# Rework of the stage hand-over: transposes spread over separate PSUM banks, start-up order of warm-up matmuls and first weight split, and simpler ordering of the low-part subtractions

A Trainium2 kernel in Tile, reviewed for correctness before it was run.

## The reference

~~~python
import math
import jax, jax.numpy as jnp
from jax import lax
import numpy as np
D_MODEL = 1024
BATCH = 1
SEQ = 256
DEPTH = 2
ATT_HEADS = 8
ATT_HEAD_DIM = 64
ATT_WIDTH = ATT_HEADS * ATT_HEAD_DIM
POOL_GROUPS = 4
POOL_GROUP_DIM = 64
POOL_WIDTH = POOL_GROUPS * POOL_GROUP_DIM
POOL_WINDOWS = (2, 4, 8, 16)
HGRN_HEADS = 4
HGRN_KEY_DIM = 64
HGRN_VAL_DIM = 64
HGRN_WIDTH = HGRN_HEADS * HGRN_KEY_DIM
MIX_WIDTH = ATT_WIDTH + POOL_WIDTH + HGRN_HEADS * HGRN_VAL_DIM
DILATED_GROUPS = ((128, 1), (512, 4), (2048, 16))
NUM_BUCKETS = 32
MAX_DISTANCE = 1024
HGRN_CHUNK = 64
D_FF = 2816
IN_SPLITS = (ATT_WIDTH, ATT_WIDTH, ATT_WIDTH, POOL_WIDTH,
             HGRN_WIDTH, HGRN_HEADS * HGRN_VAL_DIM, HGRN_WIDTH, HGRN_WIDTH,
             HGRN_HEADS * HGRN_VAL_DIM)
IN_COLS = sum(IN_SPLITS)
EPS = 1e-6
NEG = -1e30
kernel_name = "hybrid_dilated_pool_hgrn2_encoder"
def rmsnorm(x, g):
    xf = x.astype(jnp.float32)
    return xf * lax.rsqrt(jnp.mean(xf * xf, axis=-1, keepdims=True) + EPS) * g.astype(jnp.float32)
def swiglu(h, w_gate, w_up, w_down):
    return (jax.nn.silu(h @ w_gate) * (h @ w_up)) @ w_down
def t5_bucket(rel):
    half = NUM_BUCKETS // 2
    max_exact = half // 2
    base = jnp.where(rel > 0, half, 0)
    n = jnp.abs(rel)
    nf = jnp.maximum(n, 1).astype(jnp.float32)
    large = max_exact + (jnp.log(nf / max_exact) / math.log(MAX_DISTANCE / max_exact)
                         * (half - max_exact)).astype(jnp.int32)
    large = jnp.minimum(large, half - 1)
    return base + jnp.where(n < max_exact, n, large)
def group_bias(table, side, dil):
    qi = jnp.arange(side)[:, None]
    ki = jnp.arange(3 * side)[None, :]
    rel = (ki - side - qi) * dil
    return table[t5_bucket(rel)].astype(jnp.float32).transpose(2, 0, 1)
def dilated_group(q, k, v, bias, side, dil):
    B, H, S, hd = q.shape
    W = side
    L = S // dil
    nb = -(-L // W)
    Lp = nb * W
    def sub(t):
        return t.reshape(B, H, L, dil, hd).transpose(0, 1, 3, 2, 4)
    qb = jnp.pad(sub(q), ((0, 0), (0, 0), (0, 0), (0, Lp - L), (0, 0))).reshape(B, H, dil, nb, W, hd)
    def band(t):
        tp = jnp.pad(sub(t), ((0, 0), (0, 0), (0, 0), (W, Lp - L + W), (0, 0)))
        return jnp.concatenate(
            [tp[:, :, :, j * W:j * W + Lp, :].reshape(B, H, dil, nb, W, hd) for j in range(3)], axis=-2)
    kb, vb = band(k), band(v)
    s = jnp.einsum('bhrnqd,bhrnkd->bhrnqk', qb, kb) * (hd ** -0.5) + bias[:, None, None]
    qi = jnp.arange(W)[:, None]
    ki = jnp.arange(3 * W)[None, :]
    rel = ki - W - qi
    lk = jnp.arange(nb)[:, None, None] * W + ki[None] - W
    valid = (jnp.abs(rel) <= W)[None] & (lk >= 0) & (lk < L)
    s = jnp.where(valid, s, NEG)
    m = jnp.max(s, axis=-1, keepdims=True)
    p = jnp.exp(s - m)
    l = jnp.sum(p, axis=-1)
    o = jnp.einsum('bhrnqk,bhrnkd->bhrnqd', p, vb) / l[..., None]
    o = o.reshape(B, H, dil, Lp, hd)[:, :, :, :L].transpose(0, 1, 3, 2, 4).reshape(B, H, S, hd)
    m = m[..., 0].reshape(B, H, dil, Lp)[..., :L].transpose(0, 1, 3, 2).reshape(B, H, S)
    l = l.reshape(B, H, dil, Lp)[..., :L].transpose(0, 1, 3, 2).reshape(B, H, S)
    return o, m, l
def dilated_attention(zq, zk, zv, q_gain, k_gain, biases):
    B, S, _ = zq.shape
    shp = (B, S, ATT_HEADS, ATT_HEAD_DIM)
    q = rmsnorm(zq.reshape(shp), q_gain).transpose(0, 2, 1, 3)
    k = rmsnorm(zk.reshape(shp), k_gain).transpose(0, 2, 1, 3)
    v = zv.reshape(shp).astype(jnp.float32).transpose(0, 2, 1, 3)
    outs, ms, ls = [], [], []
    for (win, dil), bias in zip(DILATED_GROUPS, biases):
        o, m, l = dilated_group(q, k, v, bias, (win // 2) // dil, dil)
        outs.append(o); ms.append(m); ls.append(l)
    ms = jnp.stack(ms); ls = jnp.stack(ls); outs = jnp.stack(outs)
    wts = ls * jnp.exp(ms - jnp.max(ms, axis=0, keepdims=True))
    o = jnp.sum(wts[..., None] * outs, axis=0) / jnp.sum(wts, axis=0)[..., None]
    return o.transpose(0, 2, 1, 3).reshape(B, S, ATT_WIDTH)
def pool_mixer(u, w_pool, scale):
    B, S, _ = u.shape
    pos = jnp.arange(S)
    outs = []
    for gi, win in enumerate(POOL_WINDOWS):
        ug = u[..., gi * POOL_GROUP_DIM:(gi + 1) * POOL_GROUP_DIM].astype(jnp.float32)
        cs = jnp.concatenate([jnp.zeros((B, 1, POOL_GROUP_DIM), jnp.float32), jnp.cumsum(ug, axis=1)], axis=1)
        lo = jnp.clip(pos - win // 2, 0, S)
        hi = jnp.clip(pos + win - win // 2, 0, S)
        mean = (cs[:, hi] - cs[:, lo]) / (hi - lo).astype(jnp.float32)[None, :, None]
        outs.append(jnp.einsum('bsc,cd->bsd', mean - ug, w_pool[gi]))
    return jnp.concatenate(outs, axis=-1) * scale
def hgrn2_bidirectional(hq, hi, hf_fwd, hf_bwd, hgate, lb_fwd, lb_bwd, out_gain):
    B, S, _ = hq.shape
    C = HGRN_CHUNK
    N = S // C
    f32 = jnp.float32
    def gates(fl, lb):
        fl = fl.astype(f32)
        log_f = jnp.logaddexp(jnp.log(lb), jnp.log1p(-lb) + jax.nn.log_sigmoid(fl))
        k = (1.0 - lb) * jax.nn.sigmoid(-fl)
        return log_f, k
    g_f, k_f = gates(hf_fwd, lb_fwd)
    g_b, k_b = gates(hf_bwd, lb_bwd)
    flip = lambda t: jnp.flip(t, axis=1)
    qf, vf = hq.astype(f32), hi.astype(f32)
    def heads(t, d):
        return t.reshape(2, B, S, HGRN_HEADS, d).transpose(0, 1, 3, 2, 4)
    Q = heads(jnp.stack([qf, flip(qf)]), HGRN_KEY_DIM)
    V = heads(jnp.stack([vf, flip(vf)]), HGRN_VAL_DIM)
    G = heads(jnp.stack([g_f, flip(g_b)]), HGRN_KEY_DIM)
    K = heads(jnp.stack([k_f, flip(k_b)]), HGRN_KEY_DIM)
    def chunks(t):
        return jnp.moveaxis(t.reshape(t.shape[:3] + (N, C, t.shape[-1])), 3, 0)
    tri = jnp.tril(jnp.ones((C, C), dtype=bool))[:, :, None]
    def step(state, inp):
        qc, kc, vc, gc = inp
        b = jnp.cumsum(gc, axis=-2)
        o_inter = jnp.einsum('...tk,...kv->...tv', qc * jnp.exp(b), state)
        diff = b[..., :, None, :] - b[..., None, :, :]
        decay = jnp.exp(jnp.where(tri, diff, -jnp.inf))
        att = jnp.einsum('...tk,...sk,...tsk->...ts', qc, kc, decay)
        o_intra = jnp.einsum('...ts,...sv->...tv', att, vc)
        b_last = b[..., -1:, :]
        new_state = (jnp.swapaxes(jnp.exp(b_last), -1, -2) * state
                     + jnp.einsum('...sk,...sv->...kv', kc * jnp.exp(b_last - b), vc))
        return new_state, o_inter + o_intra
    s0 = jnp.zeros((2, B, HGRN_HEADS, HGRN_KEY_DIM, HGRN_VAL_DIM), f32)
    _, O = lax.scan(step, s0, (chunks(Q), chunks(K), chunks(V), chunks(G)))
    O = jnp.moveaxis(O, 0, 3).reshape(2, B, HGRN_HEADS, S, HGRN_VAL_DIM).transpose(0, 1, 3, 2, 4)
    o = O[0] + flip(O[1])
    o = rmsnorm(o, out_gain) * jax.nn.silu(hgate.astype(f32).reshape(B, S, HGRN_HEADS, HGRN_VAL_DIM))
    return o.reshape(B, S, HGRN_HEADS * HGRN_VAL_DIM)
def setup_inputs(seed: int = 0) -> dict:
    key = jax.random.key(seed)
    ks = jax.random.split(key, 20)
    nrm = lambda k, shape, sc: jax.random.normal(k, shape, jnp.float32) * sc
    return {
        "x": nrm(ks[0], (BATCH, SEQ, D_MODEL), 1.0),
        "ffn1_norm": 1.0 + nrm(ks[1], (DEPTH, D_MODEL), 0.1),
        "ffn1_w_gate": nrm(ks[2], (DEPTH, D_MODEL, D_FF), D_MODEL ** -0.5),
        "ffn1_w_up": nrm(ks[3], (DEPTH, D_MODEL, D_FF), D_MODEL ** -0.5),
        "ffn1_w_down": nrm(ks[4], (DEPTH, D_FF, D_MODEL), D_FF ** -0.5),
        "mix_norm": 1.0 + nrm(ks[5], (DEPTH, D_MODEL), 0.1),
        "w_in": nrm(ks[6], (DEPTH, D_MODEL, IN_COLS), D_MODEL ** -0.5),
        "q_norm": 1.0 + nrm(ks[7], (DEPTH, ATT_HEADS, ATT_HEAD_DIM), 0.1),
        "k_norm": 1.0 + nrm(ks[8], (DEPTH, ATT_HEADS, ATT_HEAD_DIM), 0.1),
        "rel_bias": nrm(ks[9], (NUM_BUCKETS, ATT_HEADS), 0.5),
        "pool_w": nrm(ks[10], (DEPTH, POOL_GROUPS, POOL_GROUP_DIM, POOL_GROUP_DIM), POOL_GROUP_DIM ** -0.5),
        "pool_scale": 1.0 + nrm(ks[11], (DEPTH, POOL_WIDTH), 0.1),
        "hgrn_lb_logits": nrm(ks[12], (2, DEPTH, HGRN_WIDTH), 1.0),
        "hgrn_norm": 1.0 + nrm(ks[13], (DEPTH, HGRN_VAL_DIM), 0.1),
        "w_out": nrm(ks[14], (DEPTH, MIX_WIDTH, D_MODEL), MIX_WIDTH ** -0.5),
        "ffn2_norm": 1.0 + nrm(ks[15], (DEPTH, D_MODEL), 0.1),
        "ffn2_w_gate": nrm(ks[16], (DEPTH, D_MODEL, D_FF), D_MODEL ** -0.5),
        "ffn2_w_up": nrm(ks[17], (DEPTH, D_MODEL, D_FF), D_MODEL ** -0.5),
        "ffn2_w_down": nrm(ks[18], (DEPTH, D_FF, D_MODEL), D_FF ** -0.5),
    }
def reference(x, ffn1_norm, ffn1_w_gate, ffn1_w_up, ffn1_w_down, mix_norm, w_in,
              q_norm, k_norm, rel_bias, pool_w, pool_scale, hgrn_lb_logits, hgrn_norm,
              w_out, ffn2_norm, ffn2_w_gate, ffn2_w_up, ffn2_w_down):
    in_dtype = x.dtype
    h_res = x.astype(jnp.float32)
    biases = [group_bias(rel_bias, (win // 2) // dil, dil) for win, dil in DILATED_GROUPS]
    lb_cum = jnp.cumsum(jax.nn.softmax(hgrn_lb_logits.astype(jnp.float32), axis=1), axis=1)
    lb_all = lb_cum - lb_cum[:, :1]
    split_idx = [int(v) for v in np.cumsum(IN_SPLITS)[:-1]]
    for l in range(DEPTH):
        h_res = h_res + 0.5 * swiglu(rmsnorm(h_res, ffn1_norm[l]), ffn1_w_gate[l], ffn1_w_up[l], ffn1_w_down[l])
        z = rmsnorm(h_res, mix_norm[l]) @ w_in[l]
        zq, zk, zv, zp, hq, hi, hff, hfb, hg = jnp.split(z, split_idx, axis=-1)
        y_att = dilated_attention(zq, zk, zv, q_norm[l], k_norm[l], biases)
        y_pool = pool_mixer(zp, pool_w[l], pool_scale[l])
        y_rec = hgrn2_bidirectional(hq, hi, hff, hfb, hg, lb_all[0, l], lb_all[1, l], hgrn_norm[l])
        h_res = h_res + jnp.concatenate([y_att, y_pool, y_rec], axis=-1) @ w_out[l]
        h_res = h_res + 0.5 * swiglu(rmsnorm(h_res, ffn2_norm[l]), ffn2_w_gate[l], ffn2_w_up[l], ffn2_w_down[l])
    return h_res.astype(in_dtype)
_drawn_inputs = setup_inputs
def setup_inputs(seed=0):
    import zlib
    import numpy as np
    out = dict(_drawn_inputs(seed))
    spreads = {}
    factors = {'q_norm': 4.349, 'k_norm': 4.621}
    for name, (base, spread) in spreads.items():
        noise = np.random.default_rng([zlib.crc32(name.encode()), seed]).standard_normal(out[name].shape)
        drawn = base * np.exp(spread * noise) if base else spread * noise
        out[name] = __import__('jax').numpy.asarray(drawn.astype(out[name].dtype))
    for name, factor in factors.items():
        out[name] = (out[name] * factor).astype(out[name].dtype)
    return out
~~~

## The kernel before

This version passed the check below.

Parts that the change does not touch are left out, as marked.

~~~python
from contextlib import ExitStack, nullcontext
import numpy as np
import concourse.bass as bass
import concourse.tile as tile
from concourse import mybir
F32 = mybir.dt.float32
F32R = mybir.dt.float32r
U8 = mybir.dt.uint8
AF = mybir.ActivationFunctionType
ALU = mybir.AluOpType
PSUM = bass.MemoryType.PSUM
DRAM = bass.MemoryType.DRAM
P = 128
D = 1024
T = 256
KC = D // P
DFF = 2816
NB = DFF // 256
DEPTH = 2
EPS = 1e-6
NEG = -1e30
LEVELS = (1, 2, 4, 8, 16)
C_GAIN = 0
C_QG = 48
C_KG = 56
C_PS = 64
C_HN = 68
C_LB = 70
C_PW = 78
N_PRM = C_PW + 512
K_ID = 0
K_BO = 128
N_CST = 256
HALF = 1024
IN_NAMES = ("hq", "q", "k", "zh", "hg", "v")
OUT_NAMES = ("pool", "rec", "a0", "a1")
WIDE = ("q", "k", "zh", "v")
IN_STEPS = [(nm, c) for nm in IN_NAMES for c in range(4 if nm in WIDE else 2)]
ORDER = (
# ... lines 40 to 52 left out
LOOK = 4
FIRST = 400
T2 = 16
FFN_HALVES = 6 * NB
IN_HALVES = 24
OUT_HALVES = 8
N_HALVES = DEPTH * (2 * FFN_HALVES + IN_HALVES + OUT_HALVES)
class Trunk:
    def __init__(self, ctx, tc, x_in, wall, prm_in, rel_in, cst_in, cst2_in, msk_in, band_in, y_out):
# ... lines 62 to 64 left out
        pool = lambda name, bufs=1, **k: ctx.enter_context(tc.tile_pool(name=name, bufs=bufs, **k))
        self.cp = pool("const")
        self.stg = pool("stage", 4)
        self.whl = pool("whl", LOOK + 1)
        self.xp = pool("xp")
        self.wk = pool("wk", 2)
        self.mx = pool("mx")
        self.pg = pool("pg", 4, space=PSUM)
        self.py = pool("py", 4, space=PSUM)
        self.dr = pool("dr", space=DRAM)
        self.stage_t, self.split_t = {}, {}
# ... lines 76 to 79 left out
        self.pins = [None, None]
        self.held = None
        self.look = LOOK
        self.x = self.cp.tile([P, 2, D], F32, name="x")
        self.prm = self.cp.tile([P, N_PRM], F32, name="prm")
        self.cst = self.cp.tile([P, N_CST], F32, name="cst")
        self.msk = self.cp.tile([P, 2 * len(LEVELS), 64], U8, name="msk")
        self.ones = self.cp.tile([P, P], F32, name="ones")
        self.bias = self.cp.tile([P, 2, 8, T], F32, name="bias")
        self.lbc = self.cp.tile([P, 3, 4], F32, name="lbc")
        self.band = self.cp.tile([P, 4, 2, T], F32, name="band")
        self.qgs = self.cp.tile([P, 8], F32, name="qgs")
        xr = x_in.rearrange("p (t d) -> p t d", t=2)
        self.ident = self.cst[:, K_ID:K_ID + P]
        nc.scalar.dma_start(self.ident, cst_in[:, K_ID:K_ID + P])
        nc.scalar.dma_start(self.prm[:, 0:C_PW], prm_in[:, 0:C_PW])
        w0 = self.stage_t[0] = self.stg.tile([P, HALF], F32, tag="stage", name="stage")
        self.n_dma = 1
        for dh in range(2):
# ... lines 99 to 101 left out
            if dh == 0:
                for j in range(2):
                    q = slice(j * HALF // 2, (j + 1) * HALF // 2)
                    nc.sync.dma_start(w0[:, q], wall[0][:, q])
        self.feed_dma(2)
        self.prm_in, self.cst_in = prm_in, cst_in
        self.bones = self.cp.tile([P, P], F32R, name="bones")
        cols = self.cp.tile([P, 4], F32, name="cols")
        self.eps, self.one = (cols[:, n:n + 1] for n in range(2))
        nc.vector.memset(self.eps, EPS)
        nc.vector.memset(self.one, 1.0)
        nc.vector.memset(self.ones, 1.0)
        self.rel_in, self.cst2_in, self.msk_in, self.band_in = rel_in, cst2_in, msk_in, band_in
    def feed_dma(self, upto):
        nc = self.nc
        while self.n_dma <= min(upto, N_HALVES - 1):
            t = self.stg.tile([P, HALF], F32, tag="stage", name="stage")
            nc.sync.dma_start(t, self.wall[self.n_dma])
            self.stage_t[self.n_dma] = t
            self.n_dma += 1
    def feed_split(self, upto):
        while self.n_split <= min(upto, N_HALVES - 1):
            self.split_part(self.n_split, 0, HALF)
            self.n_split += 1
    def split_part(self, i, c0, c1):
        nc = self.nc
        self.feed_dma(i)
        if c0 == 0:
            self.split_t[i] = (self.whl.tile([P, HALF], F32R, tag="hi", name="whi"),
                               self.whl.tile([P, HALF], F32R, tag="lo", name="wlo"))
        (hi, lo), st, s = self.split_t[i], self.stage_t[i], slice(c0, c1)
        nc.scalar.activation(hi[:, s], st[:, s], AF.Copy)
        low = lambda: nc.vector.tensor_tensor(lo[:, s], st[:, s], hi[:, s].bitcast(F32), op=ALU.subtract)
        if self.held is None:
            low()
        else:
            self.held.append(low)
    def ahead(self, i):
        self.feed_dma(i + LOOK + 4)
        self.feed_split(i + self.look)
    def mm3(self, out, wh, wl, ah, al, start, stop):
        nc = self.nc
        nc.tensor.matmul(out, lhsT=wh, rhs=ah, start=start, stop=False, skip_group_check=True)
        nc.tensor.matmul(out, lhsT=wh, rhs=al, start=False, stop=False, skip_group_check=True)
        nc.tensor.matmul(out, lhsT=wl, rhs=ah, start=False, stop=stop, skip_group_check=True)
    def mm3t(self, out, ah, al, wh, wl, start, stop):
        nc = self.nc
        nc.tensor.matmul(out, lhsT=ah, rhs=wh, start=start, stop=False, skip_group_check=True)
        nc.tensor.matmul(out, lhsT=ah, rhs=wl, start=False, stop=False, skip_group_check=True)
        nc.tensor.matmul(out, lhsT=al, rhs=wh, start=False, stop=stop, skip_group_check=True)
    def half(self, i, n):
        hi, lo = self.split_t[i]
        v = lambda t: t.rearrange("p (k c) -> p k c", k=n)
        return v(hi), v(lo)
    def late_turn(self):
        if self.pending is not None:
            self.pending()
            self.pending = None
            self.look = min(self.look + 1, LOOK)
    def gate_up(self, i0, gu, mid=None):
        for q in range(4):
            if q == 1:
                self.late_turn()
            if q == 2 and mid is not None:
                mid()
            if q == 3 and self.then is not None:
                self.then()
                self.then, self.look = None, LOOK
# ... lines 170 to 177 left out
    def proj_pair(self, i0, accs, mid=None):
# ... lines 179 to 181 left out
        for kc, n in order:
            if (kc, n) == (2, 0):
                self.late_turn()
            if (kc, n) == (KC - 1, 1) and mid is not None:
                mid()
            wh, wl = ws[n]
            self.mm3(accs[n // 2][:, n % 2, :], wh[:, kc, :], wl[:, kc, :], self.xh[:, kc, :], self.xl[:, kc, :],
                     start=(kc == 0 and n % 2 == 0), stop=(kc == KC - 1 and n % 2 == 1))
    def proj_half(self, i, acc, c):
        self.ahead(i)
        wh, wl = self.half(i, KC)
        for kc in range(KC):
            self.mm3(acc[:, c, :], wh[:, kc, :], wl[:, kc, :], self.xh[:, kc, :], self.xl[:, kc, :],
                     start=(kc == 0 and c == 0), stop=(kc == KC - 1 and c == 1))
    def wide_half(self, i, accs, c):
        self.ahead(i)
        wh, wl = self.half(i, 2)
        for tt in range(2):
            s = slice(tt * P, tt * P + P)
            for kk in range(2):
                k = 2 * c + kk
                self.mm3t(accs[tt], self.xh[:, k, s], self.xl[:, k, s], wh[:, kk, :], wl[:, kk, :],
                          start=(k == 0), stop=(k == KC - 1))
    def down(self, i, ys, ah, al, first, last, mid=None, post=None, dhs=(0, 1)):
        for dh in dhs:
            self.held = [] if post is not None else None
            self.ahead(i + dh)
            held, self.held = self.held, None
            wh, wl = self.half(i + dh, 2)
            for tt in range(2):
                s = slice(tt * P, tt * P + P)
                for f in range(2):
                    self.mm3t(ys[2 * dh + tt], ah[:, f, s], al[:, f, s], wh[:, f, :], wl[:, f, :],
                              start=(first and f == 0), stop=(last and f == 1))
                if post is not None:
                    added = post(dh, tt)
                    if (dh, tt) in ((0, 0), (1, 1)):
                        with self.tc.issue_after(added.ins):
                            for low in held:
                                low()
            if dh == 0 and mid is not None:
                mid()
    def t2(self, name, dt=F32):
        return self.wk.tile([P, 2, T], dt, tag="t2", name=name, bufs=T2)
    def split(self, src):
        hi, lo = self.t2("hi", F32R), self.t2("lo", F32R)
        self.nc.scalar.activation(hi, src, AF.Copy)
        self.nc.vector.tensor_tensor(lo, src, hi.bitcast(F32), op=ALU.subtract)
        return hi, lo
    def new_xt(self):
        self.xh = self.xp.tile([P, KC, T], F32R, tag="xh", name="xh")
        self.xl = self.xp.tile([P, KC, T], F32R, tag="xl", name="xl")
        self.ss = self.wk.tile([P, 64], F32, tag="ss", name="ss", bufs=2)[:, 0:4]
        self.xps = {}
    def behind(self, n):
        return self.tc.issue_after(self.pins[n].ins) if self.pins[n] is not None else nullcontext()
    def parts(self, stage, k, src):
        nc = self.nc
        g = self.prm[:, C_GAIN + stage * 8 + k:C_GAIN + stage * 8 + k + 1]
        with self.behind(0):
            hi = nc.scalar.activation(self.xh[:, k, :], src, AF.Copy, scale=g)
        with self.behind(1):
            lo = nc.vector.scalar_tensor_tensor(self.xl[:, k, :], src, g, self.xh[:, k, :].bitcast(F32),
                                                op0=ALU.mult, op1=ALU.subtract)
        self.pins = [hi, lo]
    def squares(self, stage, dh, tt):
        nc = self.nc
        sq = self.t2("sq").rearrange("p a t -> p (a t)")
        n = 2 * dh + tt
        nc.scalar.activation(sq, self.x[:, tt, dh * 512:dh * 512 + 512], AF.Square, accum_out=self.ss[:, n:n + 1])
        if n == 3 and stage % 3 != 2:
            self.tables = self.tc.keep_in_program_order(
                nc.scalar.preload_act_table_set("natural_log_exp_and_others"))
    def turn(self, stage, dh, tt):
        nc = self.nc
        for j in range(4):
            k = 4 * dh + j
            if tt == 0 and j % 2 == 0:
                self.xps[k // 2] = self.pg.tile([P, 2, T], F32, tag="g", name="xps")
            nc.tensor.transpose(self.xps[k // 2][:, j % 2, tt * P:tt * P + P], self.x[:, tt, k * P:k * P + P], self.ident)
        if tt == 1:
            for k in range(4 * dh, 4 * dh + 4):
                self.parts(stage, k, self.xps[k // 2][:, k % 2, :])
    def rms(self, rows=False):
        nc = self.nc
        rc = self.rc = self.wk.tile([P, 2], F32, tag="rc", name="rc", bufs=2)
        nc.vector.tensor_tensor(rc, self.ss[:, 0:2], self.ss[:, 2:4], op=ALU.add)
        with self.tc.issue_after(self.tables.ins):
            nc.scalar.activation(rc, rc, AF.Ln, scale=1.0 / D, bias=self.eps)
        nc.scalar.activation(rc, rc, AF.Exp, scale=-0.5)
        if rows:
            dg = self.wk.tile([P, 2, P], F32, tag="dg", name="dg", bufs=1)
            for tt in range(2):
                nc.vector.tensor_scalar(dg[:, tt, :], self.ident, rc[:, tt:tt + 1], None, op0=ALU.mult)
            ps = self.pg.tile([P, 512], F32, tag="g", name="rps")
            nc.tensor.matmul(ps[:, 0:T], lhsT=self.ones, rhs=dg.rearrange("p a t -> p (a t)"), start=True, stop=True)
            self.r = self.wk.tile([P, T], F32, tag="r", name="r", bufs=1)
            nc.scalar.activation(self.r, ps[:, 0:T], AF.Copy)
    def rb(self):
        return self.r[:, None, :].to_broadcast([P, 2, T])
    def ffn(self, stage, post):
        nc = self.nc
        i0 = self.cur
        seq = []
        for b in range(NB):
            seq += [("g", b), ("g+", b)]
            if b:
                seq.append(("d", b - 1))
        seq.append(("d", NB - 1))
        idx = {s: i0 + 2 * n for n, s in enumerate(seq)}
        hs = {}
        ys = None
        for b in range(NB):
            if b == 3 and stage == 0:
                self.setup_loads(silu)
            if b == 6 and stage == 0:
                self.setup()
            gu = [self.pg.tile([P, 512], F32, tag="g", name="gu") for _ in range(2)]
            self.gate_up(idx["g", b], gu, mid=turn if b == 1 else None)
            if b == 0:
                self.rms()
            g2 = self.t2("g2")
            h = self.t2("h")
            for tt in range(2):
                r = self.rc[:, tt:tt + 1]
                silu = nc.scalar.activation(g2[:, tt, :], gu[tt][:, 0:256], AF.Silu, scale=r)
                nc.vector.scalar_tensor_tensor(h[:, tt, :], gu[tt][:, 256:512], r, g2[:, tt, :], op0=ALU.mult, op1=ALU.mult)
            def turn(h=h, b=b):
                hp = self.pg.tile([P, 2, T], F32, tag="g", name="hp")
                for f in range(2):
                    for tt in range(2):
                        nc.tensor.transpose(hp[:, f, tt * P:tt * P + P], h[:, tt, f * P:f * P + P], self.ident)
                hs[b] = self.split(hp)
            if b == 0:
                ys = [self.py.tile([P, 512], F32, tag="y", name="ya") for _ in range(4)]
            else:
                self.down(idx["d", b - 1], ys, *hs[b - 1], first=(b == 1), last=False, mid=turn)
        nxt = self.xt_hook(stage)
        nxt()
        self.down(idx["d", NB - 1], ys, *hs[NB - 1], first=False, last=True,
                  post=lambda dh, tt: self.add(ys[2 * dh + tt], 0.5, dh, tt, post))
        self.cur = i0 + FFN_HALVES
    def xt_hook(self, stage):
        return self.new_xt if stage < 5 else (lambda: None)
    def add(self, y, by, dh, tt, post):
        s = self.x[:, tt, dh * 512:dh * 512 + 512]
        added = self.nc.vector.scalar_tensor_tensor(s, y, by, s, op0=ALU.mult, op1=ALU.add)
        post(dh, tt)
        return added
    def to_stage(self, stage):
        def post(dh, tt):
            self.late_turn()
            self.pending = lambda: self.turn(stage, dh, tt)
            with self.behind(0):
                self.squares(stage, dh, tt)
        return post
    def out_part(self, dh, tt):
        yr = self.y_out.rearrange("p (t d) -> p t d", t=2)
        s = slice(dh * 512, dh * 512 + 512)
        self.nc.sync.dma_start(yr[:, tt, s], self.x[:, tt, s])
    def setup_loads(self, after):
        nc = self.nc
        cst2 = self.mx.tile([32, 1024], F32, tag="dw", name="cst2", bufs=2)
        rel = self.mx.tile([32, 8], F32, tag="rel", name="rel")
        mskf = self.mx.tile([P, 2 * len(LEVELS), 64], F32, tag="Kp", name="mskf")
        with self.tc.issue_after(after.ins):
            nc.scalar.dma_start(cst2, self.cst2_in)
            nc.scalar.dma_start(rel, self.rel_in)
            nc.scalar.dma_start(self.cst[:, K_BO:], self.cst_in[:, K_BO:])
            nc.scalar.dma_start(self.prm[:, C_PW:], self.prm_in[:, C_PW:])
            nc.scalar.dma_start(mskf, self.msk_in.rearrange("p (l c) -> p l c", c=64))
            nc.scalar.dma_start(self.band, self.band_in.rearrange("p (g s t) -> p g s t", g=4, s=2))
        self.later = cst2, rel, mskf
    def setup(self):
        nc = self.nc
        cst2, rel, mskf = self.later
        nc.vector.tensor_copy(self.msk, mskf)
        nc.vector.tensor_copy(self.bones, self.cst[:, K_BO:K_BO + P])
        ps = self.pg.tile([P, 512], F32, tag="g", name="bps")
        nc.tensor.matmul(ps[0:8, :], lhsT=rel, rhs=cst2[:, 0:512], start=True, stop=True)
        brow = self.mx.tile([8, 512], F32, tag="dw", name="brow", bufs=2)
        nc.vector.scalar_tensor_tensor(brow, ps[0:8, :], -1.0, cst2[0:8, 512:1024], op0=ALU.mult, op1=ALU.subtract)
        dr = self.dr.tile([8, 512], F32, name="drow")
        nc.gpsimd.dma_start(dr, brow)
        skew = self.dr.tile([P, 8, 512], F32, name="skew")
        a, b = dr[:, :], skew[:, :, :]
        nc.gpsimd.dma_start(skew, bass.AP(tensor=a.tensor, offset=a.offset, ap=[[0, P], [512, 8], [1, 512]]))
        for qt in range(2):
            src = bass.AP(tensor=b.tensor, offset=b.offset + 255 - 128 * qt, ap=[[8 * 512 - 1, P], [512, 8], [1, 256]])
            nc.gpsimd.dma_start(self.bias[:, qt], src)
        nc.vector.scalar_tensor_tensor(self.qgs, self.prm[:, C_QG:C_QG + 8], -0.125, self.prm[:, C_KG:C_KG + 8],
                                       op0=ALU.mult, op1=ALU.mult)
    def lower_bounds(self):
        nc = self.nc
        l0 = self.prm[:, C_LB:C_LB + 4]
        l1 = self.prm[:, C_LB + 4:C_LB + 8]
        tl = lambda n: self.mx.tile([P, 4], F32, tag="lb" + n, name="lb" + n)
        m, e0, e1, s, lb, z = (tl(n) for n in ("m", "e0", "e1", "s", "lb", "z"))
        nc.vector.tensor_tensor(m, l0, l1, op=ALU.max)
        nc.vector.tensor_tensor(e0, l0, m, op=ALU.subtract)
        nc.vector.tensor_tensor(e1, l1, m, op=ALU.subtract)
        with self.tc.issue_after(self.tables.ins):
            nc.scalar.activation(e0, e0, AF.Exp)
            nc.scalar.activation(e1, e1, AF.Exp)
        nc.vector.tensor_tensor(s, e0, e1, op=ALU.add)
        nc.vector.reciprocal(s, s)
        nc.vector.tensor_tensor(e0, e0, s, op=ALU.mult)
        nc.vector.tensor_tensor(e1, e1, s, op=ALU.mult)
        nc.vector.tensor_tensor(lb, e0, e1, op=ALU.add)
        nc.vector.tensor_tensor(lb, lb, e0, op=ALU.subtract)
        nc.vector.tensor_scalar(e1, lb, -1.0, 1.0, op0=ALU.mult, op1=ALU.add)
        nc.vector.tensor_copy(self.lbc[:, 0, :], lb)
        nc.vector.tensor_copy(self.lbc[:, 2, :], e1)
        nc.vector.tensor_scalar(z, e1, 0.0, NEG, op0=ALU.is_le, op1=ALU.mult)
        nc.vector.tensor_scalar(e1, e1, 2.0 ** -40, None, op0=ALU.max)
        nc.scalar.activation(e1, e1, AF.Ln)
        nc.vector.tensor_tensor(self.lbc[:, 1, :], e1, z, op=ALU.add)
    def mixer(self, l):
        nc = self.nc
        mx, pg, py = self.mx, self.pg, self.py
        i0 = self.cur
        o0 = i0 + IN_HALVES
        V = {}
        def tl(tag, shape, dt=F32, **k):
            return mx.tile(shape, dt, tag=tag, name=tag, **k)
        def bank(name):
            return pg.tile([P, 2, T], F32, tag="g", name=name)
        def gates_evac(ga, gb):
            fl = V["fl"] = tl("dw", [P, 4, T], bufs=2)
            nc.vector.tensor_tensor(fl[:, 0:2, :], ga, self.rb(), op=ALU.mult)
            nc.vector.tensor_tensor(fl[:, 2:4, :], gb, self.rb(), op=ALU.mult)
        def gates_a():
            fl = V["fl"]
            ta = V["ta"] = tl("dw", [P, 4, T], bufs=2)
            nc.scalar.activation(ta, fl, AF.Abs)
            nc.scalar.activation(ta, ta, AF.Exp, scale=-1.0)
            nc.scalar.activation(ta, ta, AF.Ln, bias=self.one)
            nc.vector.scalar_tensor_tensor(ta, fl, 0.0, ta, op0=ALU.min, op1=ALU.subtract)
        def gates_b():
            fl, ls = V["fl"], V["ta"]
            k = V["k"] = tl("k", [P, 4, T])
            nc.vector.tensor_tensor(k, ls, fl, op=ALU.subtract)
            f = tl("dw", [P, 4, T], bufs=2)
            nc.scalar.activation(f, ls, AF.Exp)
            if l == 0:
                nc.scalar.activation(k, k, AF.Exp)
            else:
                for h in range(4):
                    nc.scalar.activation(k[:, h, :], k[:, h, :], AF.Exp, bias=self.lbc[:, 1, h:h + 1])
                    nc.vector.tensor_scalar(f[:, h, :], f[:, h, :], self.lbc[:, 2, h:h + 1], self.lbc[:, 0, h:h + 1],
                                            op0=ALU.mult, op1=ALU.add)
            V["tot", 1] = f.rearrange("p h t -> p (h t)")
        def hq_evac(acc):
            q = V["q"] = tl("q", [P, 4, T])
            r = self.r[0:64, None, 0:T].to_broadcast([64, 2, T])
            r2 = self.r[64:128, None, 0:T].to_broadcast([64, 2, T])
            nc.vector.tensor_tensor(q[0:64, 0:4:2, :], acc[0:64], r, op=ALU.mult)
            nc.vector.tensor_tensor(q[64:128, 1:4:2, :], acc[64:128], r2, op=ALU.mult)
            nc.scalar.activation(q[64:128, 0:4:2, :], q[0:64, 0:4:2, :], AF.Copy)
            nc.scalar.activation(q[0:64, 1:4:2, :], q[64:128, 1:4:2, :], AF.Copy)
        def lev_init():
            q, k, f = V["q"], V["k"], V["tot", 1].rearrange("p (h t) -> p h t", h=4)
            U = V["U"] = tl("U", [P, 4, T])
            W = V["W"] = tl("W", [P, 4, T])
            a, b = slice(0, 64), slice(64, 128)
            nc.scalar.activation(W[a], k[a], AF.Copy)
            nc.scalar.activation(U[b], k[b], AF.Copy)
            nc.vector.tensor_tensor(U[a], q[a], f[a], op=ALU.mult)
# ... lines 450 to 461 left out
        def lev_mm(m):
            if m == 0:
                ps = V["ps", m] = [py.tile([P, 512], F32, tag="y", name="lev")]
            else:
                ps = V["ps", m] = [py.tile([P, 512], F32, tag="y", name="lev") for _ in range(2)]
                U, W = V["U"], V["W"]
# ... lines 468 to 518 left out
        def rec_mm():
            ops = V["ops"] = py.tile([P, 2, T], F32, tag="y", name="ops")
            vh = V["vh"]
            for hp in range(2):
                for e in range(2):
                    h = 2 * hp + e
                    for tb in range(2):
                        for n, sb in enumerate((tb, 1 - tb)):
                            A = V["Ad"][:, 2 * h + tb, :] if sb == tb else V["Ao"][:, 4 * sb + h, :]
# ... lines 528 to 531 left out
        def head_rs(sq, tag):
            ps = pg.tile([P, 512], F32, tag="g", name="hss")
# ... lines 534 to 577 left out
        def qk_turn(which, j):
            H, L = (V[nm + which] if j else V.setdefault(nm + which, tl(nm + which, [P, 4, T], F32R)) for nm in "HL")
# ... lines 580 to 598 left out
        def att_scores(hp):
            sc = [bank("sc") for _ in range(2)]
            for qt in range(2):
                s = slice(qt * P, qt * P + P)
                for n, (a, b) in enumerate(("HH", "HL", "LH")):
                    for e in range(2):
                        p = slice(e * 64, e * 64 + 64)
                        nc.tensor.matmul(sc[e][:, qt, :], lhsT=V[a + "q"][p, hp, s], rhs=V[b + "k"][p, hp, :],
                                         start=(qt == 0 and n == 0), stop=(qt == 1 and n == 2), skip_group_check=True)
            for e in range(2):
                softmax(2 * hp + e, sc[e])
        def softmax(h, sc):
            pt = V["P", h] = self.t2("P")
            st = tl("st", [P, 8], bufs=3)
            for qt in range(2):
                nc.vector.tensor_tensor_reduce(pt[:, qt, :], sc[:, qt, :], self.bias[:, qt, h, :], scale=1.0,
                                               scalar=3.0e38, op0=ALU.add, op1=ALU.min, accum_out=st[:, qt:qt + 1])
            for qt in range(2):
                nc.scalar.activation(pt[:, qt, :], pt[:, qt, :], AF.Exp, scale=-1.0, bias=st[:, qt:qt + 1],
                                     accum_out=st[:, 4 + qt:5 + qt])
            nc.vector.reciprocal(st[:, 6:8], st[:, 4:6])
            for qt in range(2):
                nc.vector.tensor_scalar(pt[:, qt, :], pt[:, qt, :], st[:, 6 + qt:7 + qt], None, op0=ALU.mult)
        def att_tr(h):
            pt = V["P", h]
            tp = bank("tp") if ys else py.tile([P, 2, T], F32, tag="y", name="tp")
            for kt in range(2):
                for qt in range(2):
                    nc.tensor.transpose(tp[:, kt, qt * P:qt * P + P], pt[:, qt, kt * P:kt * P + P], self.ident)
            pT = V["PT", h] = self.t2("PT")
            nc.scalar.activation(pT, tp, AF.Copy)
        def att_pv(hp):
            va = V["va"]
# ... lines 632 to 634 left out
            for kt in range(2):
                for e in range(2):
                    h = 2 * hp + e
                    nc.tensor.matmul(pv[e * 64:e * 64 + 64, hp % 2, :], lhsT=va[:, kt, h * 64:h * 64 + 64],
                                     rhs=V["PT", h][:, kt, :], start=(kt == 0 and hp % 2 == 0),
                                     stop=(kt == 1 and hp % 2 == 1), skip_group_check=True)
            if hp % 2 == 1:
                V["yatt", hp // 2] = self.split(pv)
        def pool_band():
            ps = bank("pbs")
            for j in range(2):
                for st in range(2):
                    for e in range(2):
                        g = 2 * j + e
                        nc.tensor.matmul(ps[e * 64:e * 64 + 64, j, :], lhsT=V["uh"][:, st, g * 64:g * 64 + 64],
                                         rhs=self.band[:, g, st, :], start=(j == 0 and st == 0), stop=(j == 1 and st == 1),
                                         skip_group_check=True)
            pm = V["pm"] = tl("pm", [P, 2, T])
            nc.scalar.activation(pm, ps, AF.Copy)
        def pool_out():
            ps = bank("pps")
            for n in range(2):
                c = C_PW + (2 * l + n) * P
                nc.tensor.matmul(ps[:, n, :], lhsT=self.prm[:, c:c + P], rhs=V["pm"][:, n, :], start=(n == 0),
                                 stop=(n == 1), skip_group_check=True)
            yh, yl = V["ypool"] = self.t2("yh", F32R), self.t2("yl", F32R)
            for n in range(2):
                sc = self.prm[:, C_PS + 2 * l + n:C_PS + 2 * l + n + 1]
                nc.scalar.activation(yh[:, n, :], ps[:, n, :], AF.Copy, scale=sc)
                nc.vector.scalar_tensor_tensor(yl[:, n, :], ps[:, n, :], sc, yh[:, n, :].bitcast(F32),
                                               op0=ALU.mult, op1=ALU.subtract)
        ga, gb = bank("ga"), bank("gb")
        self.proj_pair(i0, (ga, gb), mid=lambda: self.rms(rows=True))
        gates_evac(ga, gb)
        if l == 0:
# ... lines 670 to 673 left out
        ev = {
            "hq": hq_evac, "hg": hg_evac,
            "q": lambda a: qk_evac("q", a), "k": lambda a: qk_evac("k", a), "v": lambda a: tok_evac(V["va"], a),
            "zh": lambda a: tok_evac(V["uh"], a),
        }
        acc = {}
        def take(n):
            nm, c = IN_STEPS[n]
            wide = nm in WIDE
            if c == 0:
                acc[nm] = [pg.tile([P, 512], F32, tag="g", name=nm) for _ in range(2)] if wide else bank(nm)
            (self.wide_half if wide else self.proj_half)(i0 + 4 + n, acc[nm], c)
            if c == (3 if wide else 1):
                ev[nm](acc[nm])
        ys = []
        def out(part):
            nm, dh = part.split("/")
            n, dh = OUT_NAMES.index(nm), int(dh)
            if n == 0 and dh == 0:
                ys.extend(py.tile([P, 512], F32, tag="y", name="wo") for _ in range(4))
            src = V["yatt", int(nm[1])] if nm[0] == "a" else V["y" + nm]
            last = n == len(OUT_NAMES) - 1
            if last and dh == 0:
                self.new_xt()
            post = lambda dh, tt: self.add(ys[2 * dh + tt], 1.0, dh, tt, self.to_stage(3 * l + 2))
            self.down(o0 + 2 * n, ys, *src, first=n == 0, last=last, post=post if last else None, dhs=(dh,))
        do = {
            "c": take, "ga": gates_a, "gb": gates_b, "uv": lev_init, "up": lev_up, "mm": lev_mm,
            "put": lev_put, "join": lev_join, "band": pool_band, "pool": pool_out, "ns": qk_scale, "nq": lambda j: qk_turn("q", j),
            "nk": lambda j: qk_turn("k", j), "sc": att_scores, "tr": att_tr, "pv": att_pv, "rec": rec_mm,
            "rn1": rec_squares, "rn2": rec_norm, "o": out,
        }
        for step in ORDER[l].split():
            nm, _, arg = step.partition(":")
            with self.tc.high_priority(offset=FIRST) if nm in ("ga", "gb", "uv", "up") else nullcontext():
                do[nm](*([int(arg) if arg.isdigit() else arg] if arg else []))
        self.cur = o0 + OUT_HALVES
    def body(self):
        nc = self.nc
        self.new_xt()
        idle = self.pg.tile([P, 512], F32, tag="g", name="idle")
        def warm(n):
            for _ in range(n):
                nc.tensor.matmul(idle[:, 0:P], lhsT=self.ones, rhs=self.ones, start=True, stop=True)
        warm(8)
        for tt in range(2):
            self.turn(0, 0, tt)
        warm(4)
        with self.behind(0), self.behind(1):
            for j in range(2):
                self.split_part(0, j * HALF // 2, (j + 1) * HALF // 2)
        self.n_split = 1
        self.feed_dma(5)
        def second():
            for tt in range(2):
                self.turn(0, 1, tt)
        def sums():
            with self.behind(0):
                for dh in range(2):
                    for tt in range(2):
                        self.squares(0, dh, tt)
        self.pending, self.then, self.look = second, sums, 0
        for l in range(DEPTH):
            self.ffn(3 * l, self.to_stage(3 * l + 1))
            self.mixer(l)
            self.ffn(3 * l + 2, self.to_stage(3 * l + 3) if l + 1 < DEPTH else self.out_part)
def trunk_kernel(tc, *aps):
    with ExitStack() as ctx:
        ctx.enter_context(tc.manual_schedule(engines={mybir.EngineType.SP, mybir.EngineType.PE}))
        Trunk(ctx, tc, *aps).body()
def _cols(w):
    n = w.shape[1] // P
    return w.reshape(KC, P, n, P).transpose(2, 1, 0, 3).reshape(n, P, HALF)
def _wides(w):
    return w.reshape(4, 2, P, 512).transpose(0, 2, 1, 3).reshape(4, P, HALF)
def _pairs(g, u):
    v = lambda w: w.reshape(4, 2, P, NB, 256).transpose(3, 0, 2, 1, 4)
    return np.concatenate([v(g), v(u)], axis=-1).reshape(4 * NB, P, HALF)
def _rows(w):
    n = w.shape[0] // 256
    return w.reshape(n, 2, P, 2, 512).transpose(0, 3, 2, 1, 4).reshape(2 * n, P, HALF)
def _in_order():
    a = np.arange
    part = lambda o: a(o, o + 256)
    ff, fb = part(2304), part(2560)
    gates = np.concatenate([np.concatenate([ff[64 * h:64 * h + 64], fb[64 * h:64 * h + 64]]) for h in range(4)])
    cols = dict(q=a(0, 512), k=a(512, 1024), v=a(1024, 1536), zh=np.concatenate([part(1536), part(2048)]), hq=part(1792), hg=part(2816))
    return [("gates", gates)] + [(n, cols[n]) for n in IN_NAMES]
def _out_order():
    a = np.arange
    rows = dict(a0=a(0, 256), a1=a(256, 512), pool=a(512, 768), rec=a(768, 1024))
    return np.concatenate([rows[n] for n in OUT_NAMES])
def _pack(inp):
    wall = np.empty((N_HALVES, P, HALF), np.float32)
    n = 0
    def put(a):
# ... lines 770 to 772 left out
    for l in range(DEPTH):
        for part in ("ffn1", "mix", "ffn2"):
            if part == "mix":
                for nm, cols in _in_order():
                    put((_wides if nm in WIDE else _cols)(inp["w_in"][l][:, cols]))
                put(_rows(inp["w_out"][l][_out_order()]))
                continue
# ... lines 780 to 803 left out
    x = np.ascontiguousarray(inp["x"][0].reshape(2, P, D).transpose(1, 0, 2).reshape(P, 2 * D))
    return x, wall, prm
def _constants():
    cst = np.zeros((P, N_CST), np.float32)
# ... lines 808 to 812 left out
    for g, win in enumerate((2, 4, 8, 16)):
        lo, hi = np.clip(t - win // 2, 0, T), np.clip(t + win - win // 2, 0, T)
        w = ((s >= lo) & (s < hi)) / (hi - lo) - (s == t)
        band[:, g] = w.astype(np.float32).reshape(2, P, T).transpose(1, 0, 2)
    rel = np.arange(511) - 255
# ... lines 818 to 824 left out
    s, t = np.arange(P)[:, None] % 64, np.arange(64)[None, :]
    same = lambda m: s // (2 * m) == t // (2 * m)
    msk = np.stack([same(m) & (s // m != t // m) & ((s < t) if d == 0 else (s > t)) for m in LEVELS for d in range(2)], 1)
    return cst, cst2, msk.astype(np.float32).reshape(P, 2 * len(LEVELS) * 64), band.reshape(P, 8 * T)
def kernel(**inputs):
    import concourse.bacc as bacc
# ... lines 831 to 836 left out
    args = [nc.dram_tensor(n, a.shape, mybir.dt.from_np(a.dtype), kind="ExternalInput").ap() for n, a in arrays.items()]
    args.append(nc.dram_tensor("y_t", (P, 2 * D), F32, kind="ExternalOutput").ap())
# ... lines 839 to 844 left out
~~~

## The change

The change shortens the gap between stages. Each of the first four transposed chunks of the residual gets its own PSUM bank, so ScalarE and VectorE can evacuate one chunk while TensorE still writes another; the last four chunks share two banks of the accumulator pool. At start-up the first weight split is slipped between the evacuation of chunks 1 and 2, and the warm-up matmuls are spread around the two transpose turns. The deferred low-part subtractions (`held`) are dropped, and the squares are issued before the late turn.

~~~diff
--- before.py
+++ after.py
@@ -130,13 +130,9 @@
             self.split_t[i] = (self.whl.tile([P, HALF], F32R, tag="hi", name="whi"),
                                self.whl.tile([P, HALF], F32R, tag="lo", name="wlo"))
         (hi, lo), st, s = self.split_t[i], self.stage_t[i], slice(c0, c1)
         nc.scalar.activation(hi[:, s], st[:, s], AF.Copy)
-        low = lambda: nc.vector.tensor_tensor(lo[:, s], st[:, s], hi[:, s].bitcast(F32), op=ALU.subtract)
-        if self.held is None:
-            low()
-        else:
-            self.held.append(low)
+        nc.vector.tensor_tensor(lo[:, s], st[:, s], hi[:, s].bitcast(F32), op=ALU.subtract)
     def ahead(self, i):
         self.feed_dma(i + LOOK + 4)
         self.feed_split(i + self.look)
     def mm3(self, out, wh, wl, ah, al, start, stop):
@@ -203,23 +199,17 @@
                 self.mm3t(accs[tt], self.xh[:, k, s], self.xl[:, k, s], wh[:, kk, :], wl[:, kk, :],
                           start=(k == 0), stop=(k == KC - 1))
     def down(self, i, ys, ah, al, first, last, mid=None, post=None, dhs=(0, 1)):
         for dh in dhs:
-            self.held = [] if post is not None else None
             self.ahead(i + dh)
-            held, self.held = self.held, None
             wh, wl = self.half(i + dh, 2)
             for tt in range(2):
                 s = slice(tt * P, tt * P + P)
                 for f in range(2):
                     self.mm3t(ys[2 * dh + tt], ah[:, f, s], al[:, f, s], wh[:, f, :], wl[:, f, :],
                               start=(first and f == 0), stop=(last and f == 1))
                 if post is not None:
-                    added = post(dh, tt)
-                    if (dh, tt) in ((0, 0), (1, 1)):
-                        with self.tc.issue_after(added.ins):
-                            for low in held:
-                                low()
+                    post(dh, tt)
             if dh == 0 and mid is not None:
                 mid()
     def t2(self, name, dt=F32):
         return self.wk.tile([P, 2, T], dt, tag="t2", name=name, bufs=T2)
@@ -251,18 +241,23 @@
         nc.scalar.activation(sq, self.x[:, tt, dh * 512:dh * 512 + 512], AF.Square, accum_out=self.ss[:, n:n + 1])
         if n == 3 and stage % 3 != 2:
             self.tables = self.tc.keep_in_program_order(
                 nc.scalar.preload_act_table_set("natural_log_exp_and_others"))
-    def turn(self, stage, dh, tt):
+    def turn(self, stage, dh, tt, between=None):
         nc = self.nc
         for j in range(4):
             k = 4 * dh + j
-            if tt == 0 and j % 2 == 0:
-                self.xps[k // 2] = self.pg.tile([P, 2, T], F32, tag="g", name="xps")
-            nc.tensor.transpose(self.xps[k // 2][:, j % 2, tt * P:tt * P + P], self.x[:, tt, k * P:k * P + P], self.ident)
+            if tt == 0 and dh == 0:
+                self.xps[k] = self.pg.tile([P, 2, T], F32, tag="g", name="xps")[:, 0, :]
+            elif tt == 0 and j < 2:
+                two = self.py.tile([P, 2, T], F32, tag="y", name="xps")
+                self.xps[k], self.xps[k + 2] = two[:, 0, :], two[:, 1, :]
+            nc.tensor.transpose(self.xps[k][:, tt * P:tt * P + P], self.x[:, tt, k * P:k * P + P], self.ident)
         if tt == 1:
             for k in range(4 * dh, 4 * dh + 4):
-                self.parts(stage, k, self.xps[k // 2][:, k % 2, :])
+                if k == 2 and between is not None:
+                    between()
+                self.parts(stage, k, self.xps[k])
     def rms(self, rows=False):
         nc = self.nc
         rc = self.rc = self.wk.tile([P, 2], F32, tag="rc", name="rc", bufs=2)
         nc.vector.tensor_tensor(rc, self.ss[:, 0:2], self.ss[:, 2:4], op=ALU.add)
@@ -324,17 +319,15 @@
     def xt_hook(self, stage):
         return self.new_xt if stage < 5 else (lambda: None)
     def add(self, y, by, dh, tt, post):
         s = self.x[:, tt, dh * 512:dh * 512 + 512]
-        added = self.nc.vector.scalar_tensor_tensor(s, y, by, s, op0=ALU.mult, op1=ALU.add)
+        self.nc.vector.scalar_tensor_tensor(s, y, by, s, op0=ALU.mult, op1=ALU.add)
         post(dh, tt)
-        return added
     def to_stage(self, stage):
         def post(dh, tt):
+            self.squares(stage, dh, tt)
             self.late_turn()
             self.pending = lambda: self.turn(stage, dh, tt)
-            with self.behind(0):
-                self.squares(stage, dh, tt)
         return post
     def out_part(self, dh, tt):
         yr = self.y_out.rearrange("p (t d) -> p t d", t=2)
         s = slice(dh * 512, dh * 512 + 512)
@@ -714,15 +707,18 @@
         idle = self.pg.tile([P, 512], F32, tag="g", name="idle")
         def warm(n):
             for _ in range(n):
                 nc.tensor.matmul(idle[:, 0:P], lhsT=self.ones, rhs=self.ones, start=True, stop=True)
+        def first():
+            with self.behind(0), self.behind(1):
+                for j in range(2):
+                    self.split_part(0, j * HALF // 2, (j + 1) * HALF // 2)
+        nc.scalar.activation(self.ones[:, 0:1], self.one, AF.Copy)
         warm(8)
-        for tt in range(2):
-            self.turn(0, 0, tt)
-        warm(4)
-        with self.behind(0), self.behind(1):
-            for j in range(2):
-                self.split_part(0, j * HALF // 2, (j + 1) * HALF // 2)
+        self.turn(0, 0, 0)
+        warm(2)
+        self.turn(0, 0, 1, between=first)
+        warm(6)
         self.n_split = 1
         self.feed_dma(5)
         def second():
             for tt in range(2):
~~~

## The check

The check is the build for the chip, then a run in the instruction-level simulator with its race detector on. The run must end, and the outputs must be finite and agree with the reference within bounds. The ways it can end:

A. it passes
B. a data race: two accesses to the same memory (SBUF, PSUM or DRAM) that nothing orders, a PSUM bank conflict among them
C. a semaphore race: a wait that different increments can meet, or an increment or clear that is not ordered with a wait and can change what the wait sees
D. deadlock or hang: instructions wait on each other for ever, whether the build finds the cycle, the simulator stops, or the run times out
E. NaN or inf turns up in an output or on the way
F. wrong values: finite, but they differ from the reference by more than the check allows
G. a read of memory that was never written or still holds another tile's data, or an access out of bounds
H. the build refuses the kernel: no space, an operand or instruction that the hardware rules do not allow, or a check of the builder such as low-precision accumulation
I. the chip stops the program with an error

## The review, before the run

**PSUM slots, steady state.** `pg` has 4 slots for tag "g" and `py` has 4 for tag "y"; each tile is one 2 KiB bank, so all 8 banks are spoken for.

At the end of an FFN, `post(0,1)` runs `turn(stage,0,0)`, which now needs four "g" banks. The `gu` tiles of the last block are free after the SiLU and multiply. `hp` is free after `split`. None of these has a later PE accessor, so four banks come free.

`turn(stage,1,0)` runs in `post(1,1)` and takes two "y" banks. `ys[0]` and `ys[1]` were read for the last time by the adds of `dh == 0`, so two slots come free without waiting on later PE work. At the following `gate_up` or `proj_pair`, the four "g" banks are released by `parts`, whose inputs are all earlier on PE. This is safe.

**PSUM slots, start-up.** `body` still opens with `idle = self.pg.tile([P, 512], F32, tag="g", name="idle")`. The PE order, fixed by `manual_schedule(engines={SP, PE})`, is:

1. `warm(8)` writes `idle`: 1 of 4 "g" slots is taken.
2. `turn(0,0,0)` allocates a tile for every k, through `self.xps[k] = self.pg.tile(...)[:, 0, :]`. Transposes k = 0, 1, 2 make 2, 3, 4 slots taken. Transpose k = 3 needs a fifth.
3. `warm(2)` writes `idle` again.
4. `turn(0,0,1)` writes the second half of xps 0..3, and `parts` reads them.
5. `warm(6)` writes `idle` for the last time.

A slot comes back only after all accessors of its tile. `idle` is held until `warm(6)`. xps 0, 1 and 2 are held until their `parts`, which need the `tt == 1` transposes. All of these sit behind the k = 3 transpose on PE, and PE may not be reordered. No free slot can therefore appear for xps[3].

The old code packed two chunks into a bank: `idle` plus two xps tiles made 3 of 4. The new count is 5 of 4. Neither `py` nor another tag can lend a bank. That it is the first-write rule that hands out slots gives no relief, because the first write of xps[3] is exactly the blocked instruction.

**Accessors after later allocations.** `feed_dma(i + LOOK + 4)` already traces a stage DMA before the split that frees its slot. That works because the split runs on ScalarE and VectorE, not behind the DMA on its own queue. Here the releasing work is on the same in-order engine as the waiter.

**Other changed places.**
- `between=first` runs after `parts` of k = 0 and 1, so `self.pins` is set when `behind` reads it. `n_split = 1` still follows it.
- `nc.scalar.activation(self.ones[:, 0:1], self.one, AF.Copy)` writes 1.0 over 1.0 after both memsets; the tile dependencies order it before `warm(8)`. Values do not change.
- Dropping `held` puts `lo` directly after `hi`. The matmuls depend on both through the tiles, and `whl` has 5 slots per tag as before.
- `squares` moving ahead of `late_turn` still follows the add that writes `x`. Only scheduling differs.
- xps indexing: for `dh == 1`, k = 4, 5 allocate and also set k = 6, 7. Each view is [P, 256], matching `xh[:, k, :]`. All eight keys are set at `tt == 0` before use.
- Two chunks sharing one "y" bank get transposes only; nothing accumulates, so cleared written-bits do no harm. Tile serialises same-bank access between engines.
- Numerics are untouched: same transposes, same split formula.

**Least trusted place:** the four "g" tiles of `turn(0, 0, 0)` while `idle` is still live in `body`. The slot cycle should be found at build time, before any simulation.

Chances: A 4%, B 1%, C 0.5%, D 91%, E 0.5%, F 0.5%, G 0.5%, H 1.5%, I 0.5%.

Forecast: D.

## The result

The version deadlocked.

~~~text
DeadlockException: Deadlock detected!
Tile xps_129 (needed by I-130, InstMatmult from kernel.py::254) is waiting for a slot of tag 'g' of pool 'pg' (bufs=4); all of that tag's slots are held by idle_113, xps_123, xps_125, xps_127.
Tile stage_159 (needed by I-160, InstDMACopy from kernel.py::119) is waiting for a slot of tag 'stage' (without tag= or offset=, a tile's tag is its name) of pool 'stage' (bufs=4); all of that tag's slots are held by stage_101, stage_103, stage_157, stage_94.
If the tiles on a line above must be live at the same time, raise bufs= for their tag or give some of them another tag.
  line 835, in kernel: with tile.TileContext(nc) as tc:
~~~

## The repair

A later version passed the same check. Against the failing version:

~~~diff
--- before.py
+++ after.py
@@ -101,19 +101,19 @@
                 nc.sync.dma_start(self.x[:, tt, s], xr[:, tt, s])
             if dh == 0:
                 for j in range(2):
                     q = slice(j * HALF // 2, (j + 1) * HALF // 2)
                     nc.sync.dma_start(w0[:, q], wall[0][:, q])
         self.feed_dma(2)
         self.prm_in, self.cst_in = prm_in, cst_in
         self.bones = self.cp.tile([P, P], F32R, name="bones")
         cols = self.cp.tile([P, 4], F32, name="cols")
-        self.eps, self.one = (cols[:, n:n + 1] for n in range(2))
+        self.eps, self.one, self.spare = (cols[:, n:n + 1] for n in range(3))
         nc.vector.memset(self.eps, EPS)
         nc.vector.memset(self.one, 1.0)
         nc.vector.memset(self.ones, 1.0)
         self.rel_in, self.cst2_in, self.msk_in, self.band_in = rel_in, cst2_in, msk_in, band_in
     def feed_dma(self, upto):
         nc = self.nc
         while self.n_dma <= min(upto, N_HALVES - 1):
             t = self.stg.tile([P, HALF], F32, tag="stage", name="stage")
             nc.sync.dma_start(t, self.wall[self.n_dma])
@@ -698,27 +698,27 @@
         }
         for step in ORDER[l].split():
             nm, _, arg = step.partition(":")
             with self.tc.high_priority(offset=FIRST) if nm in ("ga", "gb", "uv", "up") else nullcontext():
                 do[nm](*([int(arg) if arg.isdigit() else arg] if arg else []))
         self.cur = o0 + OUT_HALVES
     def body(self):
         nc = self.nc
         self.new_xt()
-        idle = self.pg.tile([P, 512], F32, tag="g", name="idle")
+        idle = self.py.tile([P, 512], F32, tag="y", name="idle")
         def warm(n):
             for _ in range(n):
                 nc.tensor.matmul(idle[:, 0:P], lhsT=self.ones, rhs=self.ones, start=True, stop=True)
         def first():
             with self.behind(0), self.behind(1):
                 for j in range(2):
                     self.split_part(0, j * HALF // 2, (j + 1) * HALF // 2)
-        nc.scalar.activation(self.ones[:, 0:1], self.one, AF.Copy)
+        nc.scalar.activation(self.spare, self.one, AF.Copy)
         warm(8)
         self.turn(0, 0, 0)
         warm(2)
         self.turn(0, 0, 1, between=first)
         warm(6)
         self.n_split = 1
         self.feed_dma(5)
         def second():
             for tt in range(2):
~~~

## Which parts matter

Each of these was run through the same check:

- only the part of the repair at lines 110 to 110 (from `self.eps, self.one = (cols[:, n:n + 1] for n in range(2))`) of the failing version: deadlocked, as before
- only the part of the repair at lines 707 to 707 (from `idle = self.pg.tile([P, 512], F32, tag="g", name="idle")`) of the failing version: passed the check

## Why

**The lines.** `idle = self.pg.tile([P, 512], F32, tag="g", name="idle")` is unchanged from the passing version. What changed is the demand beside it. The new `turn` runs `self.xps[k] = self.pg.tile([P, 2, T], F32, tag="g", name="xps")[:, 0, :]` once for every k of `dh == 0`, while the old code did so once for every two.

**The arithmetic.** Pool `pg` has `bufs=4`. The order of the PE work in `body` is fixed by `manual_schedule(engines={mybir.EngineType.SP, mybir.EngineType.PE})`:

1. `warm(8)` writes `idle`: one slot is held.
2. `turn(0, 0, 0)` writes a new tile at j = 0, 1 and 2: four are held. At j = 3 the transpose needs a fifth.
3. `warm(2)` writes `idle` again.
4. `turn(0, 0, 1, between=first)` writes the second half of each xps tile, and `parts` then reads it.
5. `warm(6)` writes `idle` for the last time.

A slot comes back only after the last access of its tile. The waiter is the transpose at j = 3 of step 2. Its holders are `idle`, whose last access is in step 5, and the first three xps tiles, whose last reads come after the transposes of step 4. Every release therefore stands behind the waiter on PE, which may not reorder.

The message shows exactly this. `xps_129` is the fourth xps tile, and its slots are held by `idle_113, xps_123, xps_125, xps_127`. The old count was `idle` plus two, which is three of four.

**The second line of the message.** `w0` is half 0, `feed_dma(2)` makes halves 1 and 2, and `feed_dma(5)` makes 3, 4 and 5. So `stage_159` is half 4, and the first three holders created are halves 0 to 2.

Half 0 is released by the split in `first()`. That split is queued by `self.behind(0), self.behind(1)` after the `parts` of k = 1, whose transposes in step 4 stand behind the stuck one. Later splits need slots of tag "hi", which are first written in code order, so they cannot overtake half 0. By this reading the stage wait is a consequence. The run with only line 707 supports it, since that run passes and changes nothing in `stage`.

**The repair.** Line 707, `idle = self.py.tile([P, 512], F32, tag="y", name="idle")`, is the cure by itself: it alone passed the check. The "g" demand becomes four of four. Pool `py` is empty at that moment, and `idle` is finished by `warm(6)`, before the later `turn(0, 1, tt)` takes two "y" tiles. This removes the cycle and silences nothing, although `pg` has no slot to spare at this point.

The tool's other hint, raising `bufs=`, has no room. Each tile is 2 × 256 × 4 = 2048 bytes, one bank, and 4 + 4 tiles already fill the eight banks that the Trainium skill's PSUM page gives.

The `self.spare` lines are not needed for the cure, and they change no slot of tag "g". Line 110 alone deadlocked as before, and the run of line 707 alone kept `nc.scalar.activation(self.ones[:, 0:1], self.one, AF.Copy)` and passed. Writing to `self.spare` spares the warm-up matmuls a dependency on ScalarE; what that gains in time is not shown.

**Not settled.** Other cures, such as leaving two chunks per bank at start-up only, were not run.

## On a chip

No program comes out of the build, so nothing reaches a chip. The limit behind it is real: by the code the two pools already claim eight one-bank tiles, and the Trainium skill's PSUM page gives eight banks, so a fifth "g" tile beside the four "y" slots has no bank to live in.

## The review in hindsight

The forecast was right, in letter and in place. The deciding step was to list the PE order of `body` and count slots by first write and last access: "Transpose k = 3 needs a fifth." It then asked for each holder whether its last access stands behind the waiter, and found `idle` held until `warm(6)` and the xps tiles until their `parts`. The message names the same four holders.

One side remark was right for `ahead` but was not carried to start-up. On `feed_dma` the review says "That works because the split runs on ScalarE and VectorE, not behind the DMA on its own queue". At start-up the split of half 0 is tied by `self.behind(0), self.behind(1)` to `parts`, and so to the stuck transposes. That explains the second line of the message, which the review did not foresee. It did not affect the forecast.

The steady-state bank counts and the judgement that the copy into `self.ones` is harmless are borne out by the run with only line 707, which passed.

## What to carry to other kernels

When a change gives each piece its own tile where two shared one before, recount the slots of that tag at every caller, start-up included, together with any scratch tile of the same tag that is still to be written later. On an engine kept in program order, a first write that needs a slot deadlocks if every holder's last access depends on later work of that engine. When a second tag appears in the message, check whether its release hangs on the first stuck instruction before repairing it. If all PSUM banks are assigned, raising `bufs=` has no room; look for a pool with free slots that can take a tile, and recount that pool up to the tile's last access.
